# A change to a kernel

A Trainium2 kernel in raw Bass. Each change is traced through the code before it is run; then its result is given, and at the end why.

## The inputs

From the reference program:

~~~python
D_MODEL = 1024
BATCH = 1
SEQ = 512
DEPTH = 1
GRID_W = 64
CTX_LEN = 256
MLA_HEADS = 8
QK_NOPE = 64
QK_ROPE = 32
QK_DIM = QK_NOPE + QK_ROPE
V_DIM = 64
Q_LORA = 384
KV_LORA = 256
ROPE_THETA = 10000.0
Q_BLOCK = 128
F_GROUPS = 4
F_GROUP_DIM = 128
D_F = F_GROUPS * F_GROUP_DIM
OFF_Q = 0
OFF_KV = OFF_Q + Q_LORA
OFF_KPE = OFF_KV + KV_LORA
OFF_F = OFF_KPE + QK_ROPE
OFF_GA = OFF_F + D_F
OFF_GB = OFF_GA + D_MODEL
N_IN = OFF_GB + D_MODEL
N_EXPERTS = 16
D_EXPERT = 512
CAPACITY_FACTOR = 2
EPS = 1e-6
LRU_HEADS = 16
LRU_HEAD_DIM = 64
D_LRU = LRU_HEADS * LRU_HEAD_DIM
SC_GROUPS = 8
SC_GROUP_DIM = 64
D_SC = SC_GROUPS * SC_GROUP_DIM
D_MIX = D_LRU + D_SC
D_IN = 2 * D_LRU + 3 * D_SC
LRU_CONV_WIDTH = 4
SC_CONV_WIDTH = 3
RG_C = 8.0
D_FF = 3 * D_MODEL
FFN_CONV_WIDTH = 3
_drawn_inputs = setup_inputs
def setup_inputs(seed=0):
    out = dict(first_inputs(seed))
    for name, value in second_inputs(seed + 1).items():
        if name != "x":
            out[name + "_2"] = value
    return out
def setup_inputs(seed=0):
    import zlib
    import numpy as np
    out = dict(_drawn_inputs(seed))
    spreads = {}
    factors = {'ctx': 5.746,
     'c_ctx': 4.001,
     'b_mod': 3.425,
     'norm1_g': 8.0,
     'q_a_norm_g': 8.0,
     'kv_a_norm_g': 8.0,
     'w_q_up': 3.367,
     'q_norm_g': 8.0,
     'k_norm_g': 8.0,
     'norm2_g': 7.982,
     'norm1_g_2': 3.651,
     'lru_ba_2': 64.0,
     'lru_bx_2': 64.0,
     'norm2_g_2': 22.408,
     'final_g_2': 7.484,
     'lru_conv_b_2': 8.0}
    for name, (base, spread) in spreads.items():
        noise = np.random.default_rng([zlib.crc32(name.encode()), seed]).standard_normal(out[name].shape)
        drawn = base * np.exp(spread * noise) if base else spread * noise
        out[name] = __import__('jax').numpy.asarray(drawn.astype(out[name].dtype))
    for name, factor in factors.items():
        out[name] = (out[name] * factor).astype(out[name].dtype)
    return out
~~~

## The kernel

This version passes the check below. Parts that the changes do not touch are left out, as marked.

~~~python
import concourse.bass as bass
from concourse import mybir
from contextlib import ExitStack
F32 = mybir.dt.float32
F32R = mybir.dt.float32r
I32 = mybir.dt.int32
ALU = mybir.AluOpType
ACT = mybir.ActivationFunctionType
AX = mybir.AxisListType
P = 128
T = 512
TC = 256
TK = T + TC
D = 1024
KD = D // P
# ... lines 16 to 24 left out
TT = T // P
KT = TK // P
NE = 16
CAP = 2 * T // NE
# ... lines 29 to 45 left out
HH = H // 2
# ... lines 47 to 54 left out
COLS = {}
# ... lines 56 to 60 left out
    COLS[_name] = _n
    _n += _w
NCOLS = _n
class Order:
    def __init__(self):
        self.at = {}
    def add(self, *name):
        assert name not in self.at, name
        self.at[name] = len(self.at)
# ... lines 70 to 73 left out
class Plan:
    def __init__(self):
        self.tiles = Order()
        self.bank, self.freed, self.prev = [], [], []
# ... lines 78 to 84 left out
    def add(self, *name, by="dve", raw=(), split=(), bank=None):
        t = len(self.tiles)
        self.tiles.add(*name)
        b = (t - self.start) % self.nb if bank is None else bank
        self.bank.append(b)
        if isinstance(by, str):
            self.counts[by] += 1
            by = (by, self.counts[by])
        self.freed.append(by)
        self.prev.append(self.owner.get(b))
        self.owner[b] = t
        for c in raw:
            self.last_user["raw", c] = t
        for c in split:
            self.last_user["split", c] = t
    def freed_count(self, t):
        return self.freed[t][1]
# ... lines 102 to 112 left out
    def add(split):
        nonlocal ns, nr
        out.append((split, ns if split else nr))
        ns, nr = ns + split, nr + (not split)
# ... lines 117 to 183 left out
RES2 = 2 * KD + PAIRS * KD
PRE_Q = 2 * KD + QL + KL
PRE_SC = PRE_Q + KD
# ... lines 187 to 192 stand in the diff
    p.add("ssq_x", by=("rcol_done", 1), bank=5)
    for g in range(4):
        p.add("rows", g, by="act", raw=(2 * g, 2 * g + 1), bank=6)
        if g == 0:
            p.add("bc_x", by=("pre_done", KD), bank=5)
        p.add("mod", g, bank=7)
    p.add("ssq_cc", by=("rcol_done", 2), bank=6)
# ... lines 200 to 225 left out
    for half in range(2):
# ... lines 227 to 234 left out
    for j in range(KD):
        c = 5 + j + max(j - 5, 0)
        p.add("gb", j, by="act", split=blocks(s1, S1_GB + j * 12 * B, 8))
        p.add("mod_b", c, by=("modb_done", c + 1))
        p.add("four_o", j, by=("resid_done", j + 1), split=blocks(s1, S1_GB + j * 12 * B + 8 * B, 4))
        if j >= 5:
            p.add("mod_b", c + 1, by=("modb_done", c + 2))
# ... lines 242 to 246 left out
        p.add("qT", h, by=("lo_done", SPLITS["q", h] + 1), bank=5)
        p.add("kT", h, 0, by=("lo_done", SPLITS["k", h, 0] + 1), bank=3)
        p.add("kT", h, 1, by=("lo_done", SPLITS["k", h, 1] + 1), bank=4)
# ... lines 250 to 255 stand in the diff
    p.add("mx_row", 0, by="act", bank=0)
    head_t(1)
    for h in range(H):
# ... lines 259 to 265 left out
            head_t(h + 2)
    p.phase(6)
    for j in range(KD):
# ... lines 269 to 279 stand in the diff
        turn[0] += 1
        p.add(*name, by=by, bank=5 + turn[0] % 3)
    def combine(i, j):
        if i >= 0:
            side("combine", i, j, by=("resid_done", 2 * KD + i * KD + j + 1))
    def xe(i, u):
        if i // 2 + 1 < GROUPS:
            side("xe", i // 2 + 1, i % 2 * 2 + u, by="act")
    for u in range(4):
        side("xe", 0, u, by="act")
# ... lines 290 to 303 left out
        for half in range(2):
# ... lines 305 to 339 left out
PLAN = make_plan()
TILE = PLAN.tiles
# ... lines 342 to 356 left out
def build(nc, stream, cols_d, x_d, ctx_d, router_d, wab_d, rope_d, rope_t_d, rot_d, dftc_d, ident_d, iota_d, out):
    with ExitStack() as ctx:
        base = 16512
        def at(name, kb, shape, dt=F32):
            return nc.alloc_sbuf_tensor_at(name, shape, dt, offset=base + int(kb * 1024))
        def sem(name):
            return ctx.enter_context(nc.semaphore(name))
# ... lines 364 to 367 left out
        R = 80
        x1 = at("x1", R + 96, [P, KD, T])
        cols = at("cols", R + 122.75, [P, NCOLS])
        mod = at("mod", R + 124.25, [P, 48, 2])
        ones = at("ones", R + 124.75, [P, P])
        ident = at("ident", R + 125.25, [P, P])
        router = at("router", R + 125.75, [P, KD, NE])
        iota = at("iota", R + 126.25, [P, CAP])
        small = at("small", R + 126.5, [P, 256])
        assert base + (R + 127.5) * 1024 <= 229368 and NCOLS * 4 <= 1536
        def part(off, n):
            return small[:, off:off + n]
        a1, a1c, a2 = part(0, 8), part(8, 8), part(16, 8)
        eps, csil = part(24, 1), part(32, 16)
        nc8, c8 = part(64, 8), part(72, 8)
# ... lines 383 to 388 stand in the diff
        hc_lo = at("hc_lo", R + 40, [P, KD, TC], F32R)
        x0 = at("x0", R + 48, [P, KD, T])
        c0 = at("c0", R + 64, [P, KD, TC])
# ... lines 392 to 442 left out
        att_lo = at("att_lo", R + 112, [P, 4, T], F32R)
        m_hi = at("m_hi", R + 0, [P, KD, T], F32R)
        m_lo = at("m_lo", R + 16, [P, KD, T], F32R)
# ... lines 446 to 452 stand in the diff
        pick_tok = at("pick_tok", R + 48, [P, 2, TT, 2 * P], F32R)
        xe = at("xe", R + 56, [P, 2, KD, 2 * P])
        ye_hi = at("ye_hi", R + 72, [P, 2, D], F32R)
# ... lines 456 to 458 left out
        ones_row = at("ones_row", R + 112, [NE, T])
        work = at("work", R + 114, [NE, T])
        chosen = at("chosen", R + 116, [NE, T])
        slots = at("slots", R + 118, [NE, T])
        slots_r = at("slots_r", R + 120, [NE, T], F32R)
        gate_s = at("gate_s", R + 112, [P, T])
        act_r = at("act_r", R + 114, [P, T])
        aff = at("aff", R + 122, [P, TT, NE])
        slots_tok = at("slots_tok", R + 122.25, [P, TT, NE])
        pair_r = at("pair_r", R + 117, [NE, 2, P], F32R)
        aff_m = at("aff_m", R + 122.5625, [P, TT])
        aff_s = at("aff_s", R + 122.59375, [P, TT])
        top8 = at("top8", R + 122.625, [NE, 8])
# ... lines 472 to 504 left out
        freed_act = sem("freed_act")
        freed_dve = sem("freed_dve")
# ... lines 507 to 513 left out
        modb_done = sem("modb_done")
# ... lines 515 to 530 left out
        ksq_done = sem("ksq_done")
        ksum_done = sem("ksum_done")
        ktok_done = sem("ktok_done")
        mx_done = sem("mx_done")
# ... lines 535 to 542 stand in the diff
        tok_lo = sem("tok_lo")
        o_raw = sem("o_raw")
        att_done = sem("att_done")
        logit_max = sem("logit_max")
        aff_exp = sem("aff_exp")
        aff_done = sem("aff_done")
        slots_done = sem("slots_done")
# ... lines 550 to 581 left out
        def full(eng, *name):
            eng.wait_ge(tile_full, TILE[name] + 1)
        @block.sync
        def _(sp):
            sp.dma_start(cols[:], cols_d).then_inc(cols_in, 16)
            def load(n, slot):
                sp.dma_start(raw[:, slot, :], stream[n, :, :]).then_inc(raw_full[slot], 16)
            for i in range(4):
                sp.dma_start(x0[:, 2 * i:2 * i + 2, :], x_d[:, 2 * i:2 * i + 2, :]).then_inc(x_in[i], 16)
            sp.dma_start(ident[:], ident_d).then_inc(ident_in, 16)
# ... lines 592 to 594 left out
            sp.dma_start(iota[:], iota_d).then_inc(consts_in, 16)
            sp.dma_start(router[:], router_d).then_inc(consts_in, 16)
# ... lines 597 to 612 left out
            for m in range(PAIRS * EX_CHUNKS):
# ... lines 614 to 619 left out
                else:
                    sp.wait_ge(tile_full, TILE["merged", KD - 1] + 1)
# ... lines 622 to 629 left out
        def _(pool):
            nc.gpsimd.memset(cpad[:], 0.0).then_inc(cpad_zero, 1)
            nc.gpsimd.memset(ones[:], 1.0).then_inc(ones_done, 1)
            def lo(c, slot, raw_slot):
# ... lines 634 to 638 left out
                nc.gpsimd.tensor_tensor(w_lo[:, slot, :], raw[:, raw_slot, :], w_hi[:, slot, :].bitcast(F32),
                                        ALU.subtract).then_inc(w_lo_done, 1)
            def token_lo():
                for t in range(TT):
                    for half in range(2):
                        pool.wait_ge(tok_done, 2 * t + half + 1)
                        w = slice(half * T, half * T + T)
                        nc.gpsimd.tensor_tensor(h2t_lo[:, t, w], h2t[:, t, w], h2t_hi[:, t, w].bitcast(F32),
                                                ALU.subtract).then_inc(tok_lo, 1)
# ... lines 648 to 652 left out
        def _(pe):
            mm = nc.tensor.matmul
            seen = [0]
            def open_tile(*name):
                t = TILE[name]
                prev = PLAN.prev[t]
                if prev is not None:
                    pe.wait_ge(freeing[PLAN.freed[prev][0]], PLAN.freed_count(prev))
                return psum[:, PLAN.bank[t], :]
# ... lines 662 to 672 left out
            def done(ins):
                ins.then_inc(tile_full, 1)
# ... lines 675 to 689 left out
            def mod_tile(g):
                o = open_tile("mod", g)
                pe.wait_ge(freed_act, PLAN.freed_count(TILE["rows", g]))
# ... lines 693 to 714 left out
            rcols = [0]
            def wait_rcol():
                rcols[0] += 1
                pe.wait_ge(rcol_done, rcols[0])
# ... lines 719 to 804 left out
            pe.wait_ge(freed_dve, PLAN.freed_count(TILE["kpe", 1]))
# ... lines 806 to 830 left out
            pe.wait_ge(freed_dve, PLAN.freed_count(TILE["rot_k"]))
# ... lines 832 to 878 left out
            def max_pair(h, q):
                b = h % 2
                for s in range(2):
                    o = open_tile("mx", h, q, s)
                    pe.wait_ge(hi_done, SPLITS["k", h, s] + 1)
                    done(mm(o[:, 0:KH], q_hi[b][0:QK, q * P:(q + 1) * P], k_hi[b][0:QK, s * KH:(s + 1) * KH],
                            start=True, stop=True))
            def max_row(h):
                o = open_tile("mx_row", h)
                pe.wait_ge(mx_done, h + 1)
# ... lines 889 to 894 stand in the diff
            max_row(0)
            head_t(1)
            for h in range(H):
                b = h % 2
                def pv(k):
                    if k == 0 and h >= 2:
                        pe.wait_ge(o_raw, h - 1)
                    pe.wait_ge(freed_act, PLAN.freed_count(TILE["sT", h, k]))
                    va = v[:, k, h // 2, h % 2:h % 2 + 2, :].rearrange("p a b -> p (a b)")
                    return mm(psum[:, 6 + h % 2, :], va, probs[:, k % 3, :], start=k == 0, stop=k == KT - 1)
                if h == 0:
                    pe.wait_ge(v_done, 3)
                for k in range(KT):
                    o = open_tile("sT", h, k)
                    if k == 0:
                        pe.wait_ge(lo_done, SPLITS["k", h, 1] + 1)
                        pe.wait_ge(freed_act, PLAN.freed_count(TILE["mx_row", h]))
# ... lines 912 to 929 left out
            def sum_squares(j, buf, slots=2):
                nsums[0] += 1
                pe.wait_ge(sq_done, SQ0 + nsums[0])
                columns(psum[:, 7, :], 0, buf[:, j % slots, :], TT, start=j == 0, stop=j == KD - 1).then_inc(sq_summed, 1)
            def rstd_rows():
                wait_rcol()
                broadcast(psum[:, 6, :], 0, TT).then_inc(bc_full, 1)
            SQ0 = 5 + QL + 2 * KL
# ... lines 938 to 968 stand in the diff
                last = nc.tensor.transpose(o[:, t * NE:(t + 1) * NE], slots[:, t * P:(t + 1) * P], ident[0:NE, 0:NE])
            done(last)
            pe.wait_ge(tok_lo, 2 * TT)
            def dispatch(g, u):
                o = open_tile("xe", g, u)
                pe.wait_ge(picks_done, TT * (g + 1))
                for k in (2 * u, 2 * u + 1):
                    ch = slice(k * P, k * P + P)
                    half = o[:, k % 2 * 2 * P:(k % 2 + 1) * 2 * P]
                    for t in range(TT):
                        x = pick_tok[:, g % 2, t, :]
                        mm(half, h2t_hi[:, t, ch], x, start=t == 0, stop=False)
# ... lines 981 to 993 left out
            def combine(i, j, first=False):
# ... lines 995 to 998 left out
                ins = mm(o, ye_hi[:, i % 2, ch], place[:, i % 2, :], start=True, stop=False)
                if first:
                    ins.then_inc(ex_used, 1)
# ... lines 1002 to 1016 left out
            pe.wait_ge(freed_act, PLAN.freed_count(TILE["xe", 0, 3]))
            for i in range(PAIRS):
# ... lines 1019 to 1021 left out
                if i % 2 == 0 and i >= 2:
                    pe.wait_ge(freed_act, PLAN.freed_count(TILE["xe", i // 2, 3]))
# ... lines 1024 to 1098 left out
            def bank_free(q, t):
                t -= 5
                if t < 0 and isinstance(q, int) and q == 0:
                    prev = PLAN.prev[FFN0 + t + 5]
                    pe.wait_ge(freeing[PLAN.freed[prev][0]], PLAN.freed_count(prev))
                elif t < 0:
                    pe.wait_ge(resid_done, q * KD + RES2 + t + KD + 1)
                elif t < 2 * FQ:
                    pe.wait_ge((accg_done, accu_done)[t % 2], q * FQ + t // 2 + 1)
                else:
                    pe.wait_ge(resid_done, q * KD + RES2 + KD + t - 2 * FQ + 1)
# ... lines 1110 to 1164 left out
        def _(act):
            A = nc.scalar.activation
            nsplit = [0]
            def split_weights(t):
                while nsplit[0] < NSPLIT and SPLIT_DUE[nsplit[0]] <= t:
# ... lines 1170 to 1176 left out
                    A(w_hi[:, c % NHL, :], raw[:, n % NRAW, :], ACT.Copy).then_inc(w_hi_done, 1)
                    nsplit[0] += 1
            def take(*name):
                split_weights(TILE[name])
                full(act, *name)
                return bank(*name)
            def hi(dst, src, **kw):
                A(dst, src, ACT.Identity if "bias" in kw else ACT.Copy, **kw).then_inc(hi_done, 1)
# ... lines 1185 to 1192 left out
            A(cpad[:, :, 0:2], col("cond", 0, 16).rearrange("p (k c) -> p k c", c=2), ACT.Silu).then_inc(silu_done, 1)
            for i in range(4):
                act.wait_ge(x_in[i], 16)
                A(sq_x0[:, 2 * i:2 * i + 2, :], x0[:, 2 * i:2 * i + 2, :], ACT.Square).then_inc(sq_done, 1)
            def rows_copy(g):
# ... lines 1198 to 1200 left out
                A(mod_rows[:, g % 2, :], o, ACT.Copy).then_inc(freed_act, 1)
# ... lines 1202 to 1212 left out
            A(sq_c0[:], c0[:], ACT.Square).then_inc(sq_done, 1)
# ... lines 1214 to 1218 left out
            A(dftc_hi[:], dftc[:], ACT.Copy).then_inc(act_seq, 1)
            def square(dst, src):
                A(dst, src, ACT.Square).then_inc(sq_done, 1)
            for j in range(QL):
                square(sq_q[:, j, :], take("cq", j))
            for s in range(2):
# ... lines 1225 to 1228 left out
                A(sqk[NOPE:QK, w], take("kpe", s)[0:ROPE, 0:n], ACT.Square).then_inc(act_seq, 1)
# ... lines 1230 to 1248 left out
            for half in range(2):
                for t in range(TT):
# ... lines 1251 to 1254 left out
                    A(sqs_q[:, n % 2, :], o[:, 0:QW], ACT.Square).then_inc(qsq_done, 1)
            for j in range(KD):
                A(ga[:, j, :], take("ga", j), ACT.Sigmoid).then_inc(freed_act, 1)
            for j in range(KD):
                o = take("gb", j)
                if j >= 2:
                    act.wait_ge(resid_done, j - 1)
                A(sg[j % 2][:], o, ACT.Sigmoid).then_inc(freed_act, 1)
                split_weights(TILE["four_o", j])
            for t in range(KT):
# ... lines 1265 to 1267 left out
                A(sqs_k[:, t % 2, :], o, ACT.Square).then_inc(ksq_done, 1)
            for t in range(KT):
                A(v[:, t, :, 0:3:2, :], take("v", t).rearrange("p (g s d) -> p g s d", g=H // 2, s=2), ACT.Copy).then_inc(freed_act, 1)
# ... lines 1271 to 1279 left out
            def max_row(h):
                A(q_hi[h % 2][QK:QK + 1, :], take("mx_row", h)[0:1, :], ACT.Copy, scale=-1.0).then_inc(freed_act, 1)
            def output(h):
# ... lines 1283 to 1287 left out
                A(rs[r0:r0 + VD, :], psum[VD - r0:2 * VD - r0, 6 + h % 2, :], ACT.Copy).then_inc(o_raw, 1)
# ... lines 1289 to 1291 left out
            for h in range(H):
# ... lines 1293 to 1295 left out
                for k in range(KT):
                    A(probs[:, k % 3, :], take("sT", h, k), ACT.Exp, scale=QK ** -0.5).then_inc(freed_act, 1)
# ... lines 1298 to 1308 left out
            act.dma_start(x1[:], x_d).then_inc(x_again, 16)
# ... lines 1310 to 1316 left out
            def residual_squares(names, buf, base, slots=2, part=None):
                for j in range(KD):
                    if names is not None:
                        split_weights(TILE[names + (j,)])
                    act.wait_ge(resid_done, base + j + 1)
                    if part is not None:
                        hi(b_hi[:, j, :], x1[:, j, :], scale=col(part, j))
                    if j >= slots:
                        act.wait_ge(sq_summed, nsq[0] - slots + 1)
                    nsq[0] += 1
                    A(buf[:, j % slots, :], x1[:, j, :], ACT.Square).then_inc(sq_done, 1)
# ... lines 1328 to 1352 stand in the diff
            for i in range(PAIRS):
                full(act, "gate_e", i)
                if i >= 1:
                    act.wait_ge(act_done, i)
                A(gate_s[:], bank("gate_e", i), ACT.Silu).then_inc(silu_e, 1)
# ... lines 1358 to 1360 left out
                if i == PAIRS - 1:
                    split_weights(TILE["ye", i, 0])
                act.wait_ge(freed_dve, PLAN.freed_count(TILE["gates", i]))
# ... lines 1364 to 1368 left out
            def lru_gates(j):
                A(lru_a[:, j, :], take("lru_r", j), ACT.Sigmoid, bias=col("lru_ba_2", j)).then_inc(freed_act, 1)
                o = take("lru_i", j)
                A(o, o, ACT.Sigmoid, bias=col("lru_bx_2", j)).then_inc(lru_i_done, 1)
                act.wait_ge(freed_act, PLAN.freed_count(TILE["lru_r", j]))
                A(lru_v[:, j, :], lru_a[:, j, :], ACT.Tanh, scale=c8[:, j:j + 1]).then_inc(av_done, 1)
            def lru_decay():
                for j in range(LRU):
                    A(lru_a[:, j, :], lru_a[:, j, :], ACT.Exp, scale=nc8[:, j:j + 1]).then_inc(act_seq, 1)
# ... lines 1378 to 1380 left out
                    A(a_sq[j % 2][:], lru_a[:, j, :], ACT.Square).then_inc(a_sq_done, 1)
                act.wait_ge(v_ready, LRU)
                for j in range(LRU):
                    A(lru_v[:, j, :], lru_v[:, j, :], ACT.Sqrt).then_inc(mult_done, 1)
# ... lines 1385 to 1399 left out
            for j in range(LRU):
# ... lines 1401 to 1403 left out
                A(o, o, ACT.Gelu_apprx_tanh).then_inc(gl_done, 1)
# ... lines 1405 to 1415 left out
            for q in range(QUARTERS):
                for i in range(FQ):
                    g = q * FQ + i
                    for half, name, acc in ((0, "ff_g", acc_g), (1, "ff_u", acc_u)):
# ... lines 1420 to 1425 left out
                        A(acc[:, g % 2, :], o, ACT.Copy, scale=wcol).then_inc(acc_done, 1)
                    act.wait_ge(accg_done, g + 1)
                    A(ff_gl[:, g % 2, :], acc_g[:, g % 2, :], ACT.Gelu_apprx_tanh).then_inc(glu_done, 1)
# ... lines 1429 to 1439 left out
        def _(dve):
            V = nc.vector
            n = [0]
            def link(ins):
                n[0] += 1
                ins.then_inc(dve_seq, 1)
                dve.wait_ge(dve_seq, n[0])
            def pre_(ins):
                ins.then_inc(pre_done, 1)
# ... lines 1449 to 1451 left out
            def take(*name):
                full(dve, *name)
                return bank(*name)
            def free(ins):
                ins.then_inc(freed_dve, 1)
            V.memset(eps, EPS).then_inc(z_done, 1)
            def mod_evac(g):
                m = MOD_M0[g]
                b = col("b_mod", m, 4).unsqueeze(2).to_broadcast([P, 4, 2])
                free(V.tensor_tensor(mod[:, m:m + 4, :], take("mod", g)[:, 0:8].rearrange("p (m c) -> p m c", c=2),
                                     b, ALU.add))
                dve.wait_ge(freed_dve, PLAN.freed_count(TILE["mod", g]))
            def mod_b_evac(k):
                m = 16 + 2 * k
                V.tensor_tensor(mod[:, m:m + 2, 0], take("mod_b", k)[:, 0:2], col("b_mod", m, 2), ALU.add)\
                    .then_inc(modb_done, 1)
            def modulation_b(c):
# ... lines 1469 to 1477 left out
                for k in range(1, KD):
                    ins = V.scalar_tensor_tensor(out=acc if k < KD - 1 else macc[:, c % 4, :, :], in0=w[:, :, k, :],
# ... lines 1480 to 1482 left out
                ins.then_inc(macc_done, 1)
            def inverse_norms(src, n, groups):
# ... lines 1485 to 1487 left out
                newton(v_, t, y, rcol[:, 0:n]).then_inc(rcol_done, 1)
# ... lines 1489 to 1528 left out
            V.tensor_reduce(sum_c[:], sq_c0[:].rearrange("p k t -> p t k"), AX.X, ALU.add).then_inc(sum_done, 1)
# ... lines 1530 to 1554 left out
            dve.wait_ge(freed_dve, PLAN.freed_count(TILE["kpe", 1]))
            def evac_lo(dst, hi_part, *name):
                o = take(*name)
                dve.wait_ge(hi_done, SPLITS[name] + 1)
                V.tensor_tensor(dst, o, hi_part.bitcast(F32), ALU.subtract).then_inc(lo_done, 1)
# ... lines 1560 to 1577 left out
            for g in range(NF + 1):
                if g < NF:
                    for half in range(2):
                        o = take("f_ch", g, half)
                        dve.wait_ge(hi_done, SPLITS["f_ch", g, half] + 1)
                        V.tensor_tensor(fc_lo[:, g % 2, half, :, :], o.rearrange("p (t c) -> p t c", t=2),
                                        fc_hi[:, g % 2, half, :, :].bitcast(F32), ALU.subtract).then_inc(lo_done, 1)
# ... lines 1585 to 1590 left out
            def q_sums(half):
                v_ = bank("uq", half, 0)[:, QW:QW + TT * HH]
                for t in range(TT):
# ... lines 1594 to 1597 left out
                    ins = V.tensor_reduce(v_[:, t * HH:(t + 1) * HH], sqs_q[:, n % 2, :].rearrange("p (h d) -> p h d", h=HH),
                                          AX.X, ALU.add)
                    ins.then_inc(qsum_done, 1)
# ... lines 1601 to 1604 left out
            def q_rows(half):
                if half == 1:
                    full(dve, "uq", 1, TT - 1)
                for t in range(TT):
# ... lines 1609 to 1615 left out
                    for f in range(2):
                        ins = V.tensor_tensor(q_sw[:, :, :, f, :], o_sw[:, :, :, 1 - f, :],
# ... lines 1618 to 1632 left out
            for j in range(KD):
# ... lines 1634 to 1638 left out
                dve.wait_ge(freed_act, PLAN.freed_count(TILE["gb", j]))
                V.tensor_tensor(gbf[:, j, :], o, sg[j % 2][:], ALU.mult).then_inc(resid_done, 1)
# ... lines 1641 to 1660 left out
            for t in range(KT):
# ... lines 1662 to 1664 left out
                V.tensor_tensor(k_tok[t][:, :, NOPE:QK], kr_tok[:, t, :].unsqueeze(1).to_broadcast([P, H, ROPE]),
                                r.to_broadcast([P, H, ROPE]), ALU.mult).then_inc(ktok_done, 1)
            full(dve, "v", KT - 1)
            V.memset(q_lo[1][QK:QK + 1, :].bitcast(F32), 0.0).then_inc(v_done, 1)
            def head_lo(h):
                b = h % 2
                for name, dst, hi_, tile, w, g in ((("q", h), q_lo[b], q_hi[b], ("qT", h), slice(0, T), "q_gain"),
# ... lines 1672 to 1674 left out
                    V.scalar_tensor_tensor(out=dst[0:QK, w], in0=bank(*tile)[0:QK, 0:w.stop - w.start],
                                           scalar=cols[0:QK, COLS[g]:COLS[g] + 1], in1=hi_[0:QK, w].bitcast(F32),
                                           op0=ALU.mult, op1=ALU.subtract).then_inc(lo_done, 1)
            def maxima(h):
                for q in range(TT):
                    for s in range(2):
                        o = take("mx", h, q, s)
                        free(V.tensor_reduce(mx2[:, 2 * q + s:2 * q + s + 1], o[:, 0:TK // 2], AX.X, ALU.max))
                dve.wait_ge(freed_dve, PLAN.freed_count(TILE["mx", h, TT - 1, 1]))
                V.tensor_reduce(mxq, mx2.rearrange("p (q s) -> p q s", s=2), AX.X, ALU.max).then_inc(mx_done, 1)
            def pair_output(j):
                dve.wait_ge(o_raw, 2 * j + 2)
# ... lines 1687 to 1692 stand in the diff
                    head_lo(h + 1)
                    maxima(h + 1)
                if h >= 2 and h % 2 == 0:
                    pair_output(h // 2 - 1)
            for j in range(3):
                lo(att_lo[:, j, :], att[:, j, :], att_hi[:, j, :], "attn", j).then_inc(lo_done, 1)
            pair_output(H // 2 - 1)
# ... lines 1700 to 1705 stand in the diff
                    if j >= 2:
                        dve.wait_ge(lo_done, SPLITS["m", j - 2] + 1)
                    free(V.tensor_tensor(m_tmp[:, j % 2, :], o, ga[:, j, :], ALU.mult))
                    dve.wait_ge(freed_dve, PLAN.freed_count(TILE["attn_o", j]))
# ... lines 1710 to 1712 left out
            def residual(j, name, base, scale=None):
                o = take(*name)
                if scale is None:
                    ins = V.tensor_tensor(x1[:, j, :], o, x1[:, j, :], ALU.add)
                else:
                    ins = V.scalar_tensor_tensor(out=x1[:, j, :], in0=o, scalar=scale, in1=x1[:, j, :],
                                                 op0=ALU.mult, op1=ALU.add)
                ins.then_inc(resid_done, 1)
            nrms = [0]
            def inverse():
                nrms[0] += 1
# ... lines 1724 to 1730 stand in the diff
                return rstd_s[:]
            def residual_parts(name, base, gain, part, scale_of):
                for j in range(KD + 1):
                    if j < KD:
                        residual(j, name + (j,), base, scale_of(j))
                    if j >= 1:
                        k = j - 1
                        dve.wait_ge(hi_done, SPLITS[part, k] + 1)
                        V.scalar_tensor_tensor(out=b_lo[:, k, :], in0=x1[:, k, :], scalar=col(gain, k),
                                               in1=b_hi[:, k, :].bitcast(F32), op0=ALU.mult, op1=ALU.subtract)\
                            .then_inc(lo_done, 1)
            lam = col("lru_lambda_2", 0, LRU)
# ... lines 1743 to 1773 stand in the diff
                if g >= 2:
                    full(dve, "gates", 2 * g - 3)
                for t in range(TT):
                    V.tensor_tensor(pick_tok[:, g % 2, t, :].rearrange("p (e c) -> p e c", e=4),
                                    slots_tok[:, t, 4 * g:4 * g + 4].unsqueeze(2).to_broadcast([P, 4, CAP]),
                                    iota[:].unsqueeze(1).to_broadcast([P, 4, CAP]), ALU.is_equal).then_inc(picks_done, 1)
            def combined(i, j):
                residual(j, ("combine", i, j), 0, mod[:, 5 * KD + j, 0:1])
            picks(0)
            aff_2 = affs[:].rearrange("p t (e s) -> p t e s", s=2)
            link(V.tensor_copy(aff_2[:, :, :, 0], aff[:]))
            V.tensor_tensor(aff_2[:, :, :, 1], aff[:], aff_2[:, :, :, 0].bitcast(F32), ALU.subtract).then_inc(affs_done, 1)
            V.tensor_copy(slots_r[:], slots[:])
            def pair_rows(i):
                V.tensor_copy(pair_r[:, i % 2, :].rearrange("p (e c) -> p e c", e=2),
                              ident[0:NE, 2 * i:2 * i + 2].unsqueeze(2).to_broadcast([NE, 2, CAP])).then_inc(pair_done, 1)
# ... lines 1790 to 1834 left out
            rstd = rstd_kept()
# ... lines 1836 to 1861 left out
            for j in range(SC):
# ... lines 1863 to 1869 left out
                dve.wait_ge(freed_dve, PLAN.freed_count(TILE["sc_c", j]))
# ... lines 1871 to 1878 left out
                dve.wait_ge(freed_dve, PLAN.freed_count(TILE["sc_x", j]))
# ... lines 1880 to 1891 left out
            for j in range(LRU + 1):
                if j < LRU:
                    o = take("lru_gate", j)
                    V.tensor_tensor(o, o, rstd, ALU.mult).then_inc(gl_in, 1)
# ... lines 1896 to 1903 left out
            rstd = rstd_kept()
            cw = COLS["ffn_conv_w_2"]
            for q in range(QUARTERS):
                for i in range(FQ + 1):
                    if i < FQ:
                        g = q * FQ + i
                        for half, name, acc in ((0, "ff_g", acc_g), (1, "ff_u", acc_u)):
                            tap = lambda k: cols[:, cw + half * 3 * FF + k * FF + g:cw + half * 3 * FF + k * FF + g + 1]
                            o = take(name, q, i)
                            V.tensor_tensor(o, o, rstd, ALU.mult).then_inc(ffz_done, 1)
# ... lines 1914 to 1932 left out
            rstd = rstd_rows()
# ... lines 1934 to 1936 left out
def kernel(**inputs):
# ... lines 1938 to 1962 left out
    for axis, pos in enumerate((tt // 64, tt % 64)):
        an = (pos.astype(f)[:, None] * inv[None, :]).astype(f)
        an = np.concatenate([an, an], axis=1).T
        rope[axis * 16:axis * 16 + 16, 0] = np.cos(an)
        rope[axis * 16:axis * 16 + 16, 1] = np.sin(an)
    swap = (np.arange(ROPE) // 16) * 16 + (np.arange(ROPE) + 8) % 16
    sign = np.where(np.arange(ROPE) % 16 < 8, -1.0, 1.0).astype(f)
    rope_t = np.zeros((P, 2 * TT + 2, ROPE), f)
    rope_t[:, :TT] = rope[:, 0].T.reshape(TT, P, ROPE).transpose(1, 0, 2)
    rope_t[:, TT:2 * TT] = (rope[:, 1].T * sign).reshape(TT, P, ROPE).transpose(1, 0, 2)
    rope_t[:, 2 * TT] = a["q_norm_g"][0][NOPE:]
    rope_t[:, 2 * TT + 1] = a["q_norm_g"][0][NOPE:][swap]
    rot = np.zeros((QK, QK), f)
    for b0 in (NOPE, NOPE + 16):
# ... lines 1977 to 1983 stand in the diff
    w_in = a["w_in"][0]
    offs = np.cumsum([0, 384, 256, 32, 512, 1024, 1024])
    wq, wkv, wkpe, wf, wga, wgb = (w_in[:, offs[i]:offs[i + 1]] for i in range(6))
    wqu, wkvu = a["w_q_up"][0], a["w_kv_up"][0].reshape(256, H, NOPE + VD)
    gb, wfo = tiles(wgb).reshape(P, KD, 8 * B), tiles(a["w_fourier"][0]).reshape(P, KD, 4 * B)
    parts = [(S1_KPE, rows(wkpe)), (S1_F, tiles(wf)),
             (S1_DFT, dft), (S1_GA, tiles(wga)), (S1_GB, np.concatenate([gb, wfo], axis=2).reshape(P, -1)),
# ... lines 1991 to 1994 left out
    for half in range(2):
# ... lines 1996 to 2028 left out
    cols = np.zeros((P, NCOLS), f)
    def put(name, vec):
        v2 = vec.reshape(-1, P).T
        cols[:, COLS[name]:COLS[name] + v2.shape[1]] = v2
# ... lines 2033 to 2036 left out
    cols[:QK, COLS["q_gain"]] = 1.0
    cols[:NOPE, COLS["q_gain"]] = a["q_norm_g"][0][:NOPE]
    cols[:QK, COLS["k_gain"]] = 1.0
    cols[:NOPE, COLS["k_gain"]] = a["k_norm_g"][0][:NOPE]
# ... lines 2041 to 2047 stand in the diff
        w = a[name][0].reshape(LRU, 2, 64, 64)
        for s in range(2):
            wab[s * 64:(s + 1) * 64, g, :, s * 64:(s + 1) * 64] = w[:, s].transpose(1, 0, 2)
    def chan(x):
        return np.ascontiguousarray(x.T.reshape(KD, P, -1).transpose(1, 0, 2))
    arrays = {"stream": stream, "cols": cols, "x": chan(a["x"][0]), "ctx": chan(a["ctx"][0]),
              "router": np.ascontiguousarray(a["w_router"][0].reshape(KD, P, NE).transpose(1, 0, 2)), "wab": wab,
              "rope": rope, "rope_t": rope_t, "rot": rot, "dftc": dftc, "ident": np.eye(P, dtype=f),
              "iota": np.ascontiguousarray(iota)}
# ... lines 2057 to 2063 left out
~~~

## The check

Each version is built for the chip and then run in the instruction-level simulator with its race detector on. The run must end, and the outputs must be finite and agree with the reference within bounds. A version can fail by a data race, a semaphore race, a deadlock, NaN or inf, wrong values, a read of memory that it has not written, or a refusal by the build. The simulator fills memory that was never written with NaN and refuses most reads of bytes that still belong to an earlier tile.

## Change 1, to the kernel above

~~~diff
--- before.py
+++ after.py
@@ -187,6 +187,7 @@
 PRE_FF = PRE_SC + SC + LRU
 GATES_AFTER = {3: (0,), 4: (1, 2), 5: (3,), 6: (4,), 7: (5,)}
 GATES_LAST = (6, 7)
+X_TOK = [(t, half) for t in range(TT) for half in range(2)]
 def make_plan():
     p = Plan()
     s1 = SPLIT0["s1"]
@@ -250,6 +251,7 @@
     def max_pair(h, q):
         for s in range(2):
             p.add("mx", h, q, s, bank=3 + s)
+    p.add("shift_r", bank=0)
     head_t(0)
     for q in range(TT):
         max_pair(0, q)
@@ -269,11 +271,13 @@
         p.add("attn_o", j, split=blocks(SPLIT0["wo"], j * 4 * B, 4))
     for j in range(KD):
         p.add("merged", j, by=("resid_done", KD + j + 1), split=blocks(SPLIT0["w_out"], j * 8 * B, 8))
-    p.add("logits", by=("logit_max", 1))
+    p.add("x_tok", 0, 0, by="act")
+    p.add("logits", by=("logit_max", 1), bank=6)
+    for t, half in X_TOK[1:4]:
+        p.add("x_tok", t, half, by="act")
     p.add("aff_t")
-    for t in range(TT):
-        p.add("h2_tok", t, 0, by="act")
-        p.add("h2_tok", t, 1, by="act")
+    for t, half in X_TOK[4:]:
+        p.add("x_tok", t, half, by="act")
     p.add("slots_tok")
     turn = [0]
     def side(*name, by="dve"):
@@ -383,6 +387,7 @@
         sp_z, sp_s, sp_s2, sp_p = part(80, 8), part(88, 8), part(96, 8), part(104, 8)
         mx2, mxq, gcol = part(112, 8), part(120, 4), part(128, 8)
         ny, rcol, kpe_s = part(136, 10), part(146, 10), part(156, KT)
+        shift_r = part(168, NE)
         h_hi = at("h_hi", R + 0, [P, KD, T], F32R)
         h_lo = at("h_lo", R + 16, [P, KD, T], F32R)
         hc_hi = at("hc_hi", R + 32, [P, KD, TC], F32R)
@@ -446,7 +451,7 @@
         m_tmp = at("m_tmp", R + 42, [P, 2, T])
         sq = at("sq", R + 48, [P, 2, T])
         sq_2 = at("sq_2", R + 48, [P, 4, T])
-        h2 = at("h2", R + 80, [P, KD, T])
+        router_g = at("router_g", R + 88, [P, KD, NE])
         h2t_hi = at("h2t_hi", R + 16, [P, TT, D], F32R)
         h2t_lo = at("h2t_lo", R + 32, [P, TT, D], F32R)
         h2t = at("h2t", R + 56, [P, TT, D])
@@ -535,8 +540,7 @@
         o_full = sem("o_full")
         v_done = sem("v_done")
         resid_done = sem("resid_done")
-        h2_done = sem("h2_done")
-        h2_pre = sem("h2_pre")
+        router_g_done = sem("router_g_done")
         rcol_done = sem("rcol_done")
         bc_full = sem("bc_full")
         tok_done = sem("tok_done")
@@ -889,6 +893,11 @@
                 for q in range(TT):
                     last = nc.tensor.transpose(o[0:1, q * P:(q + 1) * P], mxq[:, q:q + 1], ident[:])
                 done(last)
+            o = open_tile("shift_r")
+            pe.wait_ge(modb_done, 16)
+            for k in range(KD):
+                last = mm(o[:, 0:NE], mod[:, 3 * KD + k, 0:1].to_broadcast([P, P]), router[:, k, :], start=k == 0, stop=k == KD - 1)
+            done(last)
             head_t(0)
             for q in range(TT):
                 max_pair(0, q)
@@ -938,31 +947,37 @@
             merged_x = lambda k: (m_hi[:, k, :], m_lo[:, k, :])
             project_two((open_tile("merged", 0), open_tile("merged", 1)),
                         lambda i, k: weights(SPLIT0["w_out"], (i * 8 + k) * B, B), merged_x, SPLITS["m", 0])
+            lg = open_tile("logits")
+            pe.wait_ge(router_g_done, 1)
+            def logits(j):
+                pe.wait_ge(resid_done, KD + j + 1)
+                for t in range(TT):
+                    last = mm(lg[:, t * NE:(t + 1) * NE], x1[:, j, t * P:(t + 1) * P], router_g[:, j, :],
+                              start=j == 0 and t == 0, stop=j == KD - 1, skip_group_check=True)
+                return last
+            def x_tok(t, half):
+                o = open_tile("x_tok", t, half)
+                for k in range(4):
+                    last = nc.tensor.transpose(o[:, k * P:(k + 1) * P], x1[:, half * 4 + k, t * P:(t + 1) * P], ident[:])
+                done(last)
             for j in range(1, KD):
                 if j >= 2:
                     done(project(open_tile("merged", j), SPLIT0["w_out"], j * 8 * B, B, ks, merged_x))
                 sum_squares(j - 1, sq)
+                logits(j - 1)
+            x_tok(0, 0)
+            done(logits(KD - 1))
             sum_squares(KD - 1, sq)
-            rstd_rows()
-            o = open_tile("logits")
-            for k in range(KD):
-                pe.wait_ge(h2_done, k + 1)
-                for t in range(TT):
-                    last = mm(o[:, t * NE:(t + 1) * NE], h2[:, k, t * P:(t + 1) * P], router[:, k, :],
-                              start=k == 0 and t == 0, stop=k == KD - 1, skip_group_check=True)
-            done(last)
+            rcols[0] += 1
+            for t, half in X_TOK[1:4]:
+                x_tok(t, half)
             o = open_tile("aff_t")
             pe.wait_ge(aff_done, 1)
             for t in range(TT):
                 last = nc.tensor.transpose(o[0:NE, t * P:(t + 1) * P], aff[:, t, :], ident[:])
             done(last)
-            for t in range(TT):
-                for half in range(2):
-                    o = open_tile("h2_tok", t, half)
-                    for k in range(4):
-                        last = nc.tensor.transpose(o[:, k * P:(k + 1) * P], h2[:, half * 4 + k, t * P:(t + 1) * P],
-                                                   ident[:])
-                    done(last)
+            for t, half in X_TOK[4:]:
+                x_tok(t, half)
             o = open_tile("slots_tok")
             pe.wait_ge(slots_done, 1)
             for t in range(TT):
@@ -1328,25 +1343,23 @@
                 if names is not None:
                     split_weights(TILE[names + (KD - 1,)] + 1)
             residual_squares(("merged",), sq, KD)
-            for j in range(KD):
-                act.wait_ge(h2_pre, j + 1)
-                A(h2[:, j, :], h2[:, j, :], ACT.Identity, bias=mod[:, 3 * KD + j, 0:1]).then_inc(h2_done, 1)
-            full(act, "logits")
             act.wait_ge(logit_max, 1)
             A(aff[:], aff[:], ACT.Exp).then_inc(aff_exp, 1)
             act.wait_ge(sp_done, 1)
             A(sp_z, sp_z, ACT.Exp, scale=-1.0).then_inc(act_seq, 1)
-            for t in range(TT):
-                for half in range(2):
-                    o = take("h2_tok", t, half)
-                    w = slice(half * T, half * T + T)
-                    A(h2t[:, t, w], o, ACT.Copy)
-                    A(h2t_hi[:, t, w], o, ACT.Copy).then_inc(freed_act, 1)
-                    act.wait_ge(freed_act, PLAN.freed_count(TILE["h2_tok", t, half]))
-                    act.sem_inc(tok_done, 1)
+            for t, half in X_TOK:
+                o = take("x_tok", t, half)
+                w = slice(half * T, half * T + T)
+                A(h2t[:, t, w], o, ACT.Copy, scale=rcol[:, t:t + 1])
+                A(h2t_hi[:, t, w], o, ACT.Copy, scale=rcol[:, t:t + 1]).then_inc(freed_act, 1)
+                act.wait_ge(freed_act, PLAN.freed_count(TILE["x_tok", t, half]))
+                act.sem_inc(tok_done, 1)
             def dispatched(g, u):
-                A(xe[:, g % 2, 2 * u:2 * u + 2, :].rearrange("p k c -> p (k c)"), take("xe", g, u), ACT.Copy)\
-                    .then_inc(freed_act, 1)
+                o = take("xe", g, u)
+                for i, k in enumerate((2 * u, 2 * u + 1)):
+                    ins = A(xe[:, g % 2, k, :], o[:, i * 2 * P:(i + 1) * 2 * P], ACT.Identity,
+                            bias=mod[:, 3 * KD + k, 0:1], scale=a2[:, k:k + 1])
+                ins.then_inc(freed_act, 1)
             nc.scalar.preload_act_table(ACT.Silu)
             for u in range(4):
                 dispatched(0, u)
@@ -1687,6 +1700,7 @@
                 link(V.reciprocal(rs[:], rs[:]))
                 V.tensor_tensor(att[:, j, :], att[:, j, :], rs[:], ALU.mult).then_inc(att_done, 1)
             head_lo(0)
+            free(V.tensor_copy(shift_r, take("shift_r")[:, 0:NE]))
             maxima(0)
             for h in range(H):
                 if h + 1 < H:
@@ -1700,6 +1714,7 @@
             lo(att_lo[:, 3, :], att[:, 3, :], att_hi[:, 3, :], "attn", 3).then_inc(lo_done, 1)
             link(V.scalar_tensor_tensor(out=a2, in0=mod[:, 4 * KD:5 * KD, 0], scalar=1.0, in1=col("norm2_g", 0, KD),
                                         op0=ALU.add, op1=ALU.mult))
+            V.tensor_tensor(router_g[:], router[:], a2.unsqueeze(2).to_broadcast([P, KD, NE]), ALU.mult).then_inc(router_g_done, 1)
             for j in range(KD + 1):
                 if j < KD:
                     o = take("attn_o", j)
@@ -1724,7 +1739,7 @@
                 dve.wait_ge(sq_summed, nrms[0] * KD)
                 inverse_norms(psum[:, 7, :], TT, [(0, TT, 1.0 / D)])
             def rstd_rows():
-                dve.wait_ge(bc_full, nrms[0])
+                dve.wait_ge(bc_full, nrms[0] - 1)
                 return psum[:, 6, :]
             def rstd_kept():
                 link(V.tensor_copy(rstd_s[:], rstd_rows()))
@@ -1743,31 +1758,33 @@
             link(V.tensor_scalar(sp_s, lam, -1.0, None, ALU.mult))
             V.tensor_tensor(sp_z, lam, sp_s, ALU.max).then_inc(sp_done, 1)
             dve.wait_ge(x_again, 16)
+            V.memset(ones_row[:], 1.0)
             for j in range(KD):
                 residual(j, ("merged", j), KD, mod[:, 2 * KD + j, 0:1])
             inverse()
-            rstd = rstd_rows()
-            for j in range(KD):
-                V.scalar_tensor_tensor(out=h2[:, j, :], in0=x1[:, j, :], scalar=a2[:, j:j + 1], in1=rstd,
-                                       op0=ALU.mult, op1=ALU.mult).then_inc(h2_pre, 1)
+            dve.wait_ge(rcol_done, 4)
             lg = take("logits")[:, 0:TT * NE].rearrange("p (t e) -> p t e", t=TT)
-            link(V.tensor_reduce(aff_m[:], lg, AX.X, ALU.max))
-            V.tensor_tensor(aff[:], lg, aff_m[:].unsqueeze(2).to_broadcast([P, TT, NE]), ALU.subtract).then_inc(logit_max, 1)
+            link(V.tensor_tensor(aff[:], lg, rcol[:, 0:TT].unsqueeze(2).to_broadcast([P, TT, NE]), ALU.mult))
+            link(V.tensor_tensor(aff[:], aff[:], shift_r.unsqueeze(1).to_broadcast([P, TT, NE]), ALU.add))
+            link(V.tensor_reduce(aff_m[:], aff[:], AX.X, ALU.max))
+            V.tensor_tensor(aff[:], aff[:], aff_m[:].unsqueeze(2).to_broadcast([P, TT, NE]), ALU.subtract).then_inc(logit_max, 1)
             dve.wait_ge(aff_exp, 1)
             link(V.tensor_reduce(aff_s[:], aff[:], AX.X, ALU.add))
             link(V.reciprocal(aff_s[:], aff_s[:]))
             V.tensor_tensor(aff[:], aff[:], aff_s[:].unsqueeze(2).to_broadcast([P, TT, NE]), ALU.mult).then_inc(aff_done, 1)
-            V.memset(ones_row[:], 1.0)
-            o = take("aff_t")
-            free(V.tensor_copy(work[:], o[0:NE, :]))
-            dve.wait_ge(freed_dve, PLAN.freed_count(TILE["aff_t"]))
+            o = take("aff_t")[0:NE, :]
             for r in range(CAP // 8):
-                link(V.max(top8[:], work[:]))
-                link(V.match_replace(out=work[:], in_to_replace=top8[:], in_values=work[:], imm_value=-1.0))
+                src = o if r == 0 else work[:]
+                link(V.max(top8[:], src))
+                ins = V.match_replace(out=work[:], in_to_replace=top8[:], in_values=src, imm_value=-1.0)
+                if r == 0:
+                    free(ins)
+                    dve.wait_ge(freed_dve, PLAN.freed_count(TILE["aff_t"]))
+                else:
+                    link(ins)
             link(V.tensor_scalar(chosen[:], work[:], 0.0, None, ALU.is_lt))
             link(V.tensor_tensor_scan(slots[:], ones_row[:], chosen[:], 0.0, ALU.mult, ALU.add))
-            link(V.tensor_tensor(slots[:], slots[:], chosen[:], ALU.mult))
-            V.tensor_scalar(slots[:], slots[:], -1.0, None, ALU.add).then_inc(slots_done, 1)
+            V.tensor_tensor(slots[:], slots[:], chosen[:], ALU.mult).then_inc(slots_done, 1)
             free(V.tensor_copy(slots_tok[:], take("slots_tok")[:, 0:TT * NE].rearrange("p (t e) -> p t e", t=TT)))
             dve.wait_ge(freed_dve, PLAN.freed_count(TILE["slots_tok"]))
             def picks(g):
@@ -1977,7 +1994,7 @@
         for i in range(8):
             rot[b0 + 8 + i, b0 + i] = -1.0
             rot[b0 + i, b0 + 8 + i] = 1.0
-    iota = np.broadcast_to(np.arange(CAP, dtype=f), (P, CAP))
+    iota = np.broadcast_to(np.arange(1, CAP + 1, dtype=f), (P, CAP))
     w_mod = a["w_mod"][0]
     rows_a = [w_mod[(4 * c + i) * P:(4 * c + i + 1) * P, m * P:m * P + T] for m in MOD_M0 for c in range(2) for i in range(4)]
     mod = np.concatenate(rows_a + [tiles(w_mod)[:, 8 * CH:]], axis=1)
@@ -2041,7 +2058,7 @@
     cols[:QK, COLS["k_norm_g"]] = a["k_norm_g"][0]
     cond = np.stack([a["c"][0].reshape(KD, P), a["c_ctx"].reshape(KD, P)], axis=1)
     cols[:, COLS["cond"]:COLS["cond"] + 16] = cond.reshape(16, P).T
-    cols[:, COLS["slot"]] = np.arange(P) % CAP
+    cols[:, COLS["slot"]] = np.arange(P) % CAP + 1
     cols[:, COLS["sel"]:COLS["sel"] + 2] = (np.arange(P)[:, None] % 32 == np.arange(2)[None, :])
     wab = np.zeros((P, 2, LRU, P), f)
     for g, name in enumerate(("lru_wa_2", "lru_wx_2")):
~~~

### Trace

1. Hunks in order.
   - X_TOK lists the 8 (t, half) pairs.
   - Plan: new tile `shift_r`, bank 0, freed by dve. `logits` pinned to bank 6. `x_tok` replaces `h2_tok`, with order x_tok(0,0), logits, three x_tok, aff_t, four x_tok, slots_tok.
   - SBUF: `shift_r` at small[168:184]; `router_g` replaces `h2`, at R+88.
   - Semaphores: `h2_done` and `h2_pre` go; `router_g_done` comes.
   - PE: shift matmuls; logits from x1 and router_g inside the merged loop; x1 transposes; no norm2 broadcast.
   - ACT: the h2 bias pass goes; copies scaled by rcol; xe evacuated with scale a2 and a shift bias.
   - DVE: shift_r copy, router_g, `bc_full` count minus one, early ones_row memset, new logits arithmetic, first top-8 round from PSUM, 1-based slots.
   - Host: iota 1..64 and slot column plus 1.

2. Is the algebra the same? h2 = x1·rstd·a2 + shift. The logits become rstd·Σx1·(router·a2) + Σshift·router. PE sums `mod[:, 3*KD + k, 0:1].to_broadcast([P, P])` against `router[:, k, :]` for k 0..7, so every output partition holds the same 16 shift sums. DVE multiplies by rcol[token, t] and adds shift_r. Max subtraction and Exp follow. Equal up to fp32 rounding.

3. Does mod hold the shift when PE reads it? The plan's `mod_b` index runs 5,6,7,8,9,10,11,...,15 for j 0..7, and its `modb_done` count ends at 16. `mod_b_evac(15)` writes m 46..47. `pe.wait_ge(modb_done, 16)` therefore covers m 24..31. The only column read is 0, the one written.

4. Tile shift_r: PE completes it before head_t(0), in plan order. DVE runs `head_lo(0)` (lo_done only), then frees shift_r, then maxima(0), matching the dve count order. mx_row 0 takes bank 0 next and waits for that free, which DVE reaches before the maxima it needs. No cycle. Small columns: kpe_s ends at 162, shift_r is 168..183, within 256.

5. Who orders the router DMA with the earlier reads on PE and DVE? The consts_in waits stand in left-out lines; nothing can be concluded from them.

6. router_g takes 8·16·4 = 512 bytes at R+88, inside the old h2 range 80..96. It is written before the attn_o loop, earlier than h2 was. Printed neighbours do not touch it: att_lo 112..120, m 0..32, m_tmp 42..46, sq 48..52, x1 96..112, ye_hi 72..80. Attention operands possibly there would be finished, since pair_output(3) waits o_raw 8. Where ga, gbf and att_hi lie is left out, so this is a residual risk. DVE waits for a2 through link, and PE waits `router_g_done` 1.

7. Banks in phase 6, counting from 0. attn_o is 0..7 and merged 8..15, the last at banks 2,3,4,5,0,1,2,3. x_tok(0,0) is 16, bank 4, after merged 2. logits is 17, bank 6. Next 18,19,20 use banks 0,1,2 after merged 4,5,6; aff_t 21 uses bank 3 after merged 7. Then 22 uses bank 4 after x_tok(0,0), 23 bank 5, 24 bank 0, 25 bank 1, slots_tok bank 2. Each prev gives a wait. Completion order on PE is merged 7, x_tok(0,0), logits, three x_tok, aff_t, four x_tok, slots_tok: equal to the plan.

8. Can logits start in bank 6 while ACT reads head 6's output there? The first matmul follows `pe.wait_ge(resid_done, KD + j + 1)`, that is 9. DVE reaches 9 only after pair_output(3) waited o_raw 8. Closed. Only j=0, t=0 starts; the Trainium skill's PSUM page says this clears the bank's bits once, so the other 16-column slices overwrite and later j accumulate. sum_squares uses bank 7 and transposes use 0..5, so no other start clears bank 6. xe(0,0) takes bank 6 (turn 1) after logit_max, incremented after the linked PSUM read.

9. x1 reads: x_tok(0,0) needs channels 0..3, and logits(6) already waited 15. logits(7) waits 16 before the other transposes. Combine residuals rewrite x1 only after later PE tiles complete.

10. rcol count: SQ0 = 5+QL+2·KL matches squares for x, c and the joint cq/ckv norm (10 columns = 4+6), hence three inversions before this one; `rcol_done` 4 is norm2. ACT reads rcol only after `logit_max`, which follows that wait. PE skips the wait but advances `rcols[0]`, so the next broadcast waits 5. The first inverse has no broadcast, so the second has nrms 2 and waits bc_full 1: consistent.

11. Removed waits: PE no longer waits for the inversion before going on, and DVE still works in bank 7. The next PE use of bank 7 is an xe tile, after picks_done, which DVE issues later. `full(act, "logits")` is implied by logit_max. No cycle: DVE needs the eight sums and logits, both of which PE issues without ACT's later copies; aff_t needs aff_done, which needs only ACT's Exp ahead of x_tok.

12. ones_row at R+112 overlays att_lo. Its memset now stands before the merged residuals. DVE has by then taken attn_o 7, so PE's att_lo reads are complete. Merged reads only m. x1 ends at 112, so no overlap with it. The scan comes after many linked instructions.

13. Top-8: `V.max(top8[:], src)` and match_replace read PSUM once each, with top8 in SBUF; one PSUM tensor input is legal on VectorE by the skill's PSUM page. Round 0 frees aff_t and waits; rounds 1..7 use work. Dve frees after it: slots_tok, in plan order.

14. Slots: chosen·cumsum gives 1..64, and 0 for unchosen. iota is 1..64 and slot is p%64+1, so 0 never matches; before, -1 never matched 0..63. Small integers stay exact in slots_r.

15. Dispatch: each slot picks one token, so affine after gathering equals affine before. Output partitions are channels, so a2[:, k] and mod[:, 24+k] are the right pointers. Halves i·256 match `k % 2 * 2 * P`. Copy with a pointer scale already occurs in `hi(b_hi..., scale=col(part, j))`. x_tok partitions are tokens, so rcol[:, t] fits; one free increment per tile remains, on the last write. h2t_hi overlays m_lo, whose PE reads ended before logit_max.

16. Weighing: no printed line yields a fault. The riskiest new access is the logits start in bank 6, closed by the resid_done wait; router_g's early write at R+88 is the remaining exposure, through unseen layout. The forecast is a pass.

Verdict before the run: it passes the check (chance of passing: 80 in 100).

### Result

The version passed the check. It also gave the right result on a Trainium2 chip.

## Why change 1 passed

A near version read memory that it had not written, or went out of bounds:

~~~text
RuntimeError: Attempt to read data for sbuf tensor k_hi1_122 (id: 79) accessed memory that's potentially conflicting with
  - shift_r_136 (line 365, 
~~~

From that version to this one:

~~~diff
--- before.py
+++ after.py
@@ -388,4 +388,5 @@
         mx2, mxq, gcol = part(112, 8), part(120, 4), part(128, 8)
         ny, rcol, kpe_s = part(136, 10), part(146, 10), part(156, KT)
+        shift_r = part(168, NE)
         h_hi = at("h_hi", R + 0, [P, KD, T], F32R)
         h_lo = at("h_lo", R + 16, [P, KD, T], F32R)
@@ -452,5 +453,4 @@
         sq_2 = at("sq_2", R + 48, [P, 4, T])
         router_g = at("router_g", R + 88, [P, KD, NE])
-        shift_r = at("shift_r", R + 88.5, [P, NE])
         h2t_hi = at("h2t_hi", R + 16, [P, TT, D], F32R)
         h2t_lo = at("h2t_lo", R + 32, [P, TT, D], F32R)
@@ -1701,5 +1701,5 @@
                 V.tensor_tensor(att[:, j, :], att[:, j, :], rs[:], ALU.mult).then_inc(att_done, 1)
             head_lo(0)
-            free(V.tensor_copy(shift_r[:], take("shift_r")[:, 0:NE]))
+            free(V.tensor_copy(shift_r, take("shift_r")[:, 0:NE]))
             maxima(0)
             for h in range(H):
@@ -1766,5 +1766,5 @@
             lg = take("logits")[:, 0:TT * NE].rearrange("p (t e) -> p t e", t=TT)
             link(V.tensor_tensor(aff[:], lg, rcol[:, 0:TT].unsqueeze(2).to_broadcast([P, TT, NE]), ALU.mult))
-            link(V.tensor_tensor(aff[:], aff[:], shift_r[:].unsqueeze(1).to_broadcast([P, TT, NE]), ALU.add))
+            link(V.tensor_tensor(aff[:], aff[:], shift_r.unsqueeze(1).to_broadcast([P, TT, NE]), ALU.add))
             link(V.tensor_reduce(aff_m[:], aff[:], AX.X, ALU.max))
             V.tensor_tensor(aff[:], aff[:], aff_m[:].unsqueeze(2).to_broadcast([P, TT, NE]), ALU.subtract).then_inc(logit_max, 1)
~~~

The easiest place to break is the home of `shift_r`, because DVE writes it right after `head_lo(0)`, before any head has run, and needs it until the logits. This version puts it at `part(168, NE)`: columns 168 to 183 of `small`, clear of `kpe_s` (156 to 161) and within 256.

The near version used `at("shift_r", R + 88.5, [P, NE])`. Its message says that a read of `k_hi1` conflicts with `shift_r`, so these bytes lie in the second head buffer. The reader is likely an odd head's matmul on `k_hi[b]`. The k_hi1 allocation itself is left out. The message gives the deciding rule: the simulator refuses most reads of a tensor where another tensor laid over it has since been written. The move to `small` removes the overlap.

`router_g` occupies R+88 to R+88.5, probably in the same buffer, but is written only after `pair_output(H // 2 - 1)`, whose `dve.wait_ge(o_raw, 2 * j + 2)` waits for 8. By then all eight heads have been read out, so no score matmul still needs `k_hi`. How the near version behaves on a chip is not run. By the code, `head_t(1)` follows `max_row(0)`, which waits for `mx_done`, and DVE gives that only after the copy: head 1's keys are written after `shift_r` and would overwrite it where they cover its bytes, before the logits need it. The copy itself would damage only parts of `k_hi1` that were written earlier and not again for each head; the lines that would show such a part are left out.

The trace in hindsight. The forecast was right. Step 4 decided it: columns 168 to 183 against `kpe_s` ending at 162, with 256 available. It checked the space but did not mention that the value must outlive all heads, which is the risk the near version met. Step 6 came closest, closing attention operands under `router_g` with o_raw 8, and rested on an unseen layout for `ga`, `gbf` and `att_hi`; the pass settles that in the simulator. Step 5 left the router load's wait open because the lines are left out; the pass settles it too. Step 10's split of the ten rcol columns as 4+6 was inferred from lines not printed, and the run agrees with count 4. Recounted and sound: banks in step 7, modb_done 16, resid_done 9, and eight top-8 rounds.

To carry over. When a change computes a small value before a phase and reads it after, check that its bytes overlay no buffer live during that phase. A neighbour at almost the same address may be safe only because it is written after the phase's last wait.
